# Load order of the norm gain tables at kernel start, and the Vector engine's waits on them

A Trainium2 kernel in raw Bass, reviewed for correctness before it was run.

## The reference

~~~python
import math
import jax, jax.numpy as jnp
from jax import lax
import numpy as np
D_MODEL = 1024
BATCH = 1
SEQ = 256
DEPTH = 2
HEAD_DIM = 64
A_HEADS = D_MODEL // (4 * HEAD_DIM)
A_VDIM = 2 * HEAD_DIM
B_HEADS = D_MODEL // (2 * HEAD_DIM)
C_HEADS = D_MODEL // HEAD_DIM
Q_BLOCK = 128
N_GROUPS = 4
EXPERTS_PER_GROUP = 4
N_EXPERTS = N_GROUPS * EXPERTS_PER_GROUP
TOP_K = 2
D_EXPERT = D_MODEL
MOE_BLOCK = 128
EPS = 1e-6
N_EVEN = (DEPTH + 1) // 2
N_ODD = DEPTH // 2
kernel_name = 'hybrid_diff_stickbreak_fox_hmoe'
def rms_norm(x, g):
    xf = x.astype(jnp.float32)
    y = xf * lax.rsqrt(jnp.mean(xf * xf, axis=-1, keepdims=True) + EPS)
    return (y * g.astype(jnp.float32)).astype(x.dtype)
def to_heads(x, n, d):
    b, s, _ = x.shape
    return x.reshape(b, s, n, d).transpose(0, 2, 1, 3)
def from_heads(x):
    b, h, s, d = x.shape
    return x.transpose(0, 2, 1, 3).reshape(b, s, h * d)
def to_blocks(x):
    b, h, s = x.shape[:3]
    y = x.reshape((b, h, s // Q_BLOCK, Q_BLOCK) + x.shape[3:])
    return jnp.moveaxis(y, 2, 0)
def from_blocks(y):
    y = jnp.moveaxis(y, 0, 2)
    b, h, nb, q = y.shape[:4]
    return y.reshape((b, h, nb * q) + y.shape[4:])
def alibi_slopes(n):
    return np.array([2.0 ** (-8.0 * (i + 1) / n) for i in range(n)], dtype=np.float32)
def diff_attention(q1, q2, k1, k2, v, lam):
    s_len = q1.shape[2]
    scale = HEAD_DIM ** -0.5
    kpos = jnp.arange(s_len)
    slopes = jnp.asarray(alibi_slopes(A_HEADS))
    def block(args):
        qb1, qb2, i = args
        tpos = i * Q_BLOCK + jnp.arange(Q_BLOCK)
        dist = (tpos[:, None] - kpos[None, :]).astype(jnp.float32)
        causal = dist >= 0
        bias = -slopes[:, None, None] * dist
        def probs(qb, k):
            sc = jnp.einsum('bhqd,bhkd->bhqk', qb, k).astype(jnp.float32) * scale + bias
            return jax.nn.softmax(jnp.where(causal, sc, -jnp.inf), axis=-1)
        p = probs(qb1, k1) - lam * probs(qb2, k2)
        return jnp.einsum('bhqk,bhkd->bhqd', p.astype(v.dtype), v)
    nb = s_len // Q_BLOCK
    out = lax.map(block, (to_blocks(q1), to_blocks(q2), jnp.arange(nb)))
    return from_blocks(out)
def stick_breaking_attention(q, k, v):
    s_len = q.shape[2]
    scale = HEAD_DIM ** -0.5
    kpos = jnp.arange(s_len)
    def block(args):
        qb, i = args
        tpos = i * Q_BLOCK + jnp.arange(Q_BLOCK)
        before = tpos[:, None] > kpos[None, :]
        z = jnp.einsum('bhqd,bhkd->bhqk', qb, k).astype(jnp.float32) * scale
        log_beta = jax.nn.log_sigmoid(z)
        log_keep = jnp.where(before, jax.nn.log_sigmoid(-z), 0.0)
        acc = lax.cumsum(log_keep, axis=3, reverse=True) - log_keep
        w = jnp.where(before, jnp.exp(log_beta + acc), 0.0)
        return jnp.einsum('bhqk,bhkd->bhqd', w.astype(v.dtype), v)
    nb = s_len // Q_BLOCK
    out = lax.map(block, (to_blocks(q), jnp.arange(nb)))
    return from_blocks(out)
def forgetting_attention(q, k, v, cum_logf):
    s_len = q.shape[2]
    scale = HEAD_DIM ** -0.5
    kpos = jnp.arange(s_len)
    def block(args):
        qb, fb, i = args
        tpos = i * Q_BLOCK + jnp.arange(Q_BLOCK)
        causal = tpos[:, None] >= kpos[None, :]
        sc = jnp.einsum('bhqd,bhkd->bhqk', qb, k).astype(jnp.float32) * scale
        sc = sc + (fb[..., :, None] - cum_logf[..., None, :])
        p = jax.nn.softmax(jnp.where(causal, sc, -jnp.inf), axis=-1)
        return jnp.einsum('bhqk,bhkd->bhqd', p.astype(v.dtype), v)
    nb = s_len // Q_BLOCK
    out = lax.map(block, (to_blocks(q), to_blocks(cum_logf), jnp.arange(nb)))
    return from_blocks(out)
def even_mixer(h, w_in, q_gain, k_gain, lam_q1, lam_k1, lam_q2, lam_k2, subln_g, w_out, layer):
    b, s, _ = h.shape
    qa = A_HEADS * 2 * HEAD_DIM
    va = A_HEADS * A_VDIM
    qb = B_HEADS * HEAD_DIM
    cuts = list(np.cumsum([qa, qa, va, qb, qb]))
    proj = h @ w_in
    a_q, a_k, a_v, b_q, b_k, b_v = jnp.split(proj, cuts, axis=-1)
    a_q = rms_norm(a_q.reshape(b, s, A_HEADS, 2, HEAD_DIM), q_gain)
    a_k = rms_norm(a_k.reshape(b, s, A_HEADS, 2, HEAD_DIM), k_gain)
    q1 = a_q[..., 0, :].transpose(0, 2, 1, 3)
    q2 = a_q[..., 1, :].transpose(0, 2, 1, 3)
    k1 = a_k[..., 0, :].transpose(0, 2, 1, 3)
    k2 = a_k[..., 1, :].transpose(0, 2, 1, 3)
    lam_init = 0.8 - 0.6 * math.exp(-0.3 * layer)
    f32 = jnp.float32
    lam = (jnp.exp(jnp.sum(lam_q1.astype(f32) * lam_k1.astype(f32)))
           - jnp.exp(jnp.sum(lam_q2.astype(f32) * lam_k2.astype(f32))) + lam_init)
    o_a = diff_attention(q1, q2, k1, k2, to_heads(a_v, A_HEADS, A_VDIM), lam)
    o_a = rms_norm(o_a, subln_g) * (1.0 - lam_init)
    o_b = stick_breaking_attention(to_heads(b_q, B_HEADS, HEAD_DIM),
                                   to_heads(b_k, B_HEADS, HEAD_DIM),
                                   to_heads(b_v, B_HEADS, HEAD_DIM))
    o = jnp.concatenate([from_heads(o_a), from_heads(o_b)], axis=-1)
    return o @ w_out
def odd_mixer(h, w_in, b_f, q_gain, k_gain, w_out):
    b, s, _ = h.shape
    w = C_HEADS * HEAD_DIM
    proj = h @ w_in
    q, k, v, f = jnp.split(proj, [w, 2 * w, 3 * w], axis=-1)
    q = rms_norm(q.reshape(b, s, C_HEADS, HEAD_DIM), q_gain).transpose(0, 2, 1, 3)
    k = rms_norm(k.reshape(b, s, C_HEADS, HEAD_DIM), k_gain).transpose(0, 2, 1, 3)
    v = to_heads(v, C_HEADS, HEAD_DIM)
    log_f = jax.nn.log_sigmoid(f.astype(jnp.float32) + b_f.astype(jnp.float32))
    cum = jnp.cumsum(log_f, axis=1).transpose(0, 2, 1)
    o = forgetting_attention(q, k, v, cum)
    return from_heads(o) @ w_out
def hier_moe(h, w_group, b_group, w_router, b_router, w_gate, w_up, w_down):
    b, s, d = h.shape
    xt = h.reshape(-1, d)
    n = xt.shape[0]
    f32 = jnp.float32
    g_logits = (xt @ w_group).astype(f32) + b_group.astype(f32)
    g_probs = jax.nn.softmax(g_logits, axis=-1)
    g_idx = jnp.argmax(g_logits, axis=-1).astype(jnp.int32)
    g_w = jnp.take_along_axis(g_probs, g_idx[:, None], axis=1)
    e_logits = ((xt @ w_router).astype(f32) + b_router.astype(f32)).reshape(n, N_GROUPS, EXPERTS_PER_GROUP)
    e_in = jnp.take_along_axis(e_logits, g_idx[:, None, None], axis=1)[:, 0]
    top_v, top_i = lax.top_k(e_in, TOP_K)
    top_w = jax.nn.softmax(top_v, axis=-1) * g_w
    expert = g_idx[:, None] * EXPERTS_PER_GROUP + top_i.astype(jnp.int32)
    nk = n * TOP_K
    e_flat = expert.reshape(-1)
    w_flat = top_w.reshape(-1)
    tok_flat = jnp.arange(nk, dtype=jnp.int32) // TOP_K
    order = jnp.argsort(e_flat)
    e_sorted = e_flat[order]
    counts = jnp.bincount(e_flat, length=N_EXPERTS)
    starts = jnp.cumsum(counts) - counts
    padded = (counts + MOE_BLOCK - 1) // MOE_BLOCK * MOE_BLOCK
    pad_ends = jnp.cumsum(padded)
    pad_starts = pad_ends - padded
    dest = pad_starts[e_sorted] + jnp.arange(nk) - starts[e_sorted]
    n_blocks = -(-nk // MOE_BLOCK) + N_EXPERTS
    p = n_blocks * MOE_BLOCK
    tok_buf = jnp.zeros((p,), jnp.int32).at[dest].set(tok_flat[order])
    w_buf = jnp.zeros((p,), f32).at[dest].set(w_flat[order])
    x_buf = xt[tok_buf].reshape(n_blocks, MOE_BLOCK, d)
    blk_e = jnp.searchsorted(pad_ends, jnp.arange(n_blocks) * MOE_BLOCK, side='right')
    blk_e = jnp.minimum(blk_e, N_EXPERTS - 1)
    def expert_block(args):
        xb, e = args
        return (jax.nn.silu(xb @ w_gate[e]) * (xb @ w_up[e])) @ w_down[e]
    y_buf = lax.map(expert_block, (x_buf, blk_e)).reshape(p, d)
    y_buf = y_buf * w_buf[:, None].astype(y_buf.dtype)
    out = jax.ops.segment_sum(y_buf, tok_buf, num_segments=n)
    return out.reshape(b, s, d).astype(h.dtype)
def setup_inputs(seed: int = 0) -> dict:
    key = jax.random.key(seed)
    ks = iter(jax.random.split(key, 32))
    nrm = lambda shape, scale: jax.random.normal(next(ks), shape, jnp.float32) * scale
    gain = lambda shape: 1.0 + nrm(shape, 0.02)
    d = D_MODEL
    return {
        'x': nrm((BATCH, SEQ, d), 1.0),
        'norm_mix_g': gain((DEPTH, d)),
        'norm_ffn_g': gain((DEPTH, d)),
        'ab_w_in': nrm((N_EVEN, d, 3 * d), d ** -0.5),
        'a_q_gain': gain((N_EVEN, HEAD_DIM)),
        'a_k_gain': gain((N_EVEN, HEAD_DIM)),
        'a_lam_q1': nrm((N_EVEN, HEAD_DIM), 0.1),
        'a_lam_k1': nrm((N_EVEN, HEAD_DIM), 0.1),
        'a_lam_q2': nrm((N_EVEN, HEAD_DIM), 0.1),
        'a_lam_k2': nrm((N_EVEN, HEAD_DIM), 0.1),
        'a_subln_g': gain((N_EVEN, A_VDIM)),
        'ab_w_out': nrm((N_EVEN, d, d), d ** -0.5),
        'c_w_in': nrm((N_ODD, d, 3 * d + C_HEADS), d ** -0.5),
        'c_b_f': jax.random.uniform(next(ks), (N_ODD, C_HEADS), jnp.float32, 2.0, 5.0),
        'c_q_gain': gain((N_ODD, HEAD_DIM)),
        'c_k_gain': gain((N_ODD, HEAD_DIM)),
        'c_w_out': nrm((N_ODD, d, d), d ** -0.5),
        'moe_w_group': nrm((DEPTH, d, N_GROUPS), d ** -0.5),
        'moe_b_group': nrm((DEPTH, N_GROUPS), 0.01),
        'moe_w_router': nrm((DEPTH, d, N_EXPERTS), d ** -0.5),
        'moe_b_router': nrm((DEPTH, N_EXPERTS), 0.01),
        'moe_w_gate': nrm((DEPTH, N_EXPERTS, d, D_EXPERT), d ** -0.5),
        'moe_w_up': nrm((DEPTH, N_EXPERTS, d, D_EXPERT), d ** -0.5),
        'moe_w_down': nrm((DEPTH, N_EXPERTS, D_EXPERT, d), D_EXPERT ** -0.5),
    }
def reference(x, norm_mix_g, norm_ffn_g, ab_w_in, a_q_gain, a_k_gain, a_lam_q1, a_lam_k1,
              a_lam_q2, a_lam_k2, a_subln_g, ab_w_out, c_w_in, c_b_f, c_q_gain, c_k_gain,
              c_w_out, moe_w_group, moe_b_group, moe_w_router, moe_b_router, moe_w_gate,
              moe_w_up, moe_w_down):
    for layer in range(DEPTH):
        i = layer // 2
        h = rms_norm(x, norm_mix_g[layer])
        if layer % 2 == 0:
            mix = even_mixer(h, ab_w_in[i], a_q_gain[i], a_k_gain[i], a_lam_q1[i], a_lam_k1[i],
                             a_lam_q2[i], a_lam_k2[i], a_subln_g[i], ab_w_out[i], layer)
        else:
            mix = odd_mixer(h, c_w_in[i], c_b_f[i], c_q_gain[i], c_k_gain[i], c_w_out[i])
        x = x + mix
        h = rms_norm(x, norm_ffn_g[layer])
        x = x + hier_moe(h, moe_w_group[layer], moe_b_group[layer], moe_w_router[layer],
                         moe_b_router[layer], moe_w_gate[layer], moe_w_up[layer], moe_w_down[layer])
    return x
_drawn_inputs = setup_inputs
def setup_inputs(seed=0):
    import zlib
    import numpy as np
    out = dict(_drawn_inputs(seed))
    spreads = {}
    factors = {'a_lam_k2': 3.506,
     'c_q_gain': 8.0,
     'c_k_gain': 5.213,
     'moe_b_group': 4.358,
     'moe_b_router': 5.781}
    for name, (base, spread) in spreads.items():
        noise = np.random.default_rng([zlib.crc32(name.encode()), seed]).standard_normal(out[name].shape)
        drawn = base * np.exp(spread * noise) if base else spread * noise
        out[name] = __import__('jax').numpy.asarray(drawn.astype(out[name].dtype))
    for name, factor in factors.items():
        out[name] = (out[name] * factor).astype(out[name].dtype)
    return out
~~~

## The kernel before

This version passed the check below.

Parts that the change does not touch are left out, as marked.

~~~python
import math
from contextlib import ExitStack
import concourse.bass as bass
from concourse import mybir
F32 = mybir.dt.float32
F32R = mybir.dt.float32r
BF16 = mybir.dt.bfloat16
I32 = mybir.dt.int32
ALU = mybir.AluOpType
ACT = mybir.ActivationFunctionType
AX_X = mybir.AxisListType.X
P = 128
D = 1024
T = 256
NT = T // P
NC = D // P
HALF = D // 2
SUB = NC // 2
COLS = 512
UNITS = 6
UNIT = SUB * D
HD = 64
A_HEADS, B_HEADS, C_HEADS = 4, 8, 16
JOBS = 8
N_GROUPS, PER_GROUP = 4, 4
N_EXPERTS = N_GROUPS * PER_GROUP
NR = N_GROUPS + N_EXPERTS
RING = 8
SPARE = RING
QUAD = 4
QUAD_UNITS = QUAD * UNITS
PLACES = [(SPARE, 0) if i == RING else ((i - (i > RING)) % RING, (i - (i > RING)) // RING)
          for i in range(QUAD_UNITS)]
USES = [sum(1 for s, _ in PLACES if s == slot) for slot in range(RING + 1)]
SLOTS = 64
ROUNDS = T // SLOTS
EPS = 1e-6
NEG = -1e30
SW = 3 * P
LAYERS = 2
LAM_INIT = 0.8 - 0.6 * math.exp(-0.3 * 0)
STEPS = 2 * UNITS
SCALE = HD ** -0.5
ROOTS_EVEN = 5
EVEN_UNITS = [("norm", 0), ("norm", 4), ("v", 0), ("scaled", 8), ("plain", 12), ("v", HALF)]
ODD_UNITS = [("norm", 0), ("norm", 4), ("norm", 8), ("norm", 12), ("v", 0), ("v", HALF)]
PLAN = [EVEN_UNITS, ODD_UNITS]
class LayerSignals:
    def __init__(self, nc, ctx, layer, shared):
        def sem(name):
            return ctx.enter_context(nc.semaphore(f"{name}_{layer}"))
# ... lines 52 to 94 left out
        if layer % 2 == 0:
# ... lines 96 to 99 left out
            self.sub_applied = sem("sub_applied")
        else:
            self.pt_dve = sem("pt_dve")
            self.forget_psum = sem("forget_psum")
# ... lines 104 to 106 left out
def trunk(nc, x, norm_mix_g, norm_ffn_g, ab_w_in, a_q_gain, a_k_gain, a_lam_q1, a_lam_k1, a_lam_q2,
          a_lam_k2, a_subln_g, ab_w_out, c_w_in, c_b_f, c_q_gain, c_k_gain, c_w_out, moe_w_group,
          moe_b_group, moe_w_router, moe_b_router, moe_w_gate, moe_w_up, moe_w_down, out):
    with ExitStack() as ctx:
        def sb(name, shape, dt=F32):
            return ctx.enter_context(nc.sbuf_tensor(name, shape, dt))
        def sem(name):
            return ctx.enter_context(nc.semaphore(name))
# ... lines 115 to 160 left out
        earlier = sb("earlier", [P, PER_GROUP, PER_GROUP])
        gain_mix = sb("gain_mix", [P, LAYERS, NC])
        gain_ffn = sb("gain_ffn", [P, LAYERS, NC])
        g_qk = sb("g_qk", [P, LAYERS, 2])
        g_sub = sb("g_sub", [P, 1])
        lam_in = probs_flat[:, SW:SW + 4 * HD].rearrange("p (a b) -> p a b", a=4)
# ... lines 167 to 170 left out
        b_f = sb("b_f", [96, 1])
        w_rt = sb("w_rt", [P, LAYERS, NC, NR])
        b_rt = sb("b_rt", [P, LAYERS, NR])
        ssq = sb("ssq", [P, 2 * NT])
        root_x = sb("root_x", [P, T])
# ... lines 176 to 178 left out
        nmax = sb("nmax", [P, 2, 4])
        rsum = sb("rsum", [P, 2, 4])
        rinv = sb("rinv", [P, 2, 4])
        forget = [probs_flat[0:96, T * i:T * (i + 1)] for i in range(5)]
        root_parts = probs_flat[0:96, 5 * T:5 * T + T // 2].bitcast(BF16)
        cum = [sb(f"cum{i}", [96, T], BF16) for i in range(3)]
        cum_pos = sb("cum_pos", [96, T], BF16)
        cum_neg = sb("cum_neg", [96, T], BF16)
        fn_high = rounded("fn_high", [P, NT, D], v_at)
        fn_low = rounded("fn_low", [P, NT, D], attention_at)
        v_flat = attention[:, :, :].rearrange("p a b -> p (a b)")[:, NT * D:]
        lg = v_flat[:, 0:NT * NR].rearrange("p (t n) -> p t n", t=NT)
        rt = v_flat[:, 64:64 + 14 * NT * 4].rearrange("p (k t n) -> p k t n", k=14, t=NT)
        picked = v_flat[:, 386:418].rearrange("p (t g e) -> p t g e", t=NT, g=N_GROUPS)
        beats = v_flat[:, 192:256].rearrange("p (k t e) -> p k t e", k=2, t=NT)
        weight_of = v_flat[:, 256:256 + NT * (ROUNDS * N_EXPERTS + 1)].rearrange("p (t e) -> p t e", t=NT)
        chosen_bf = sb("chosen_bf", [P, NT, N_EXPERTS], BF16)
        most = sb("most", [P, 2])
        slot_of = sb("slot_of", [P, NT, ROUNDS * N_EXPERTS + 1])
        last_quads = sb("last_quads", [P, LAYERS], I32)
        qk_flat = qkT[:, :, :].rearrange("p a b -> p (a b)")
        xT = qk_flat[:, 0:512].rearrange("p (s h t) -> p s h t", s=SUB, h=2)
        take = rounded("take", [P, NT, 3 * SLOTS], attention_at + 4 * (NT * D + 512))
        giveT = [qk_flat[:, 1024 + T * i:1024 + T * (i + 1)] for i in range(2)]
        give = qk_flat[:, 768:1024].rearrange("p (t s) -> p t s", t=NT)
        gathered_sb = qk_flat[:, 1536:2048]
        sig = qk_flat[:, 2048:2560]
        hid = qk_flat[:, 2560:3072]
        hidT = qk_flat[:, 3072:3584].rearrange("p (s t) -> p s t", s=SUB)
        y_sb = qk_flat[:, 3584:4096]
        bank = [ctx.enter_context(nc.psum_tensor(f"bank{i}", [P, COLS], F32)) for i in range(8)]
        ACC, GATE, UP, Y, MISC = bank[0:4], bank[4], bank[5], bank[6], bank[7]
        O_BANK, SUM_BANK = bank[6], bank[7]
        pool_step = sem("pool_step")
        consts_made = sem("consts_made")
        act_step = sem("act_step")
        dve_step = sem("dve_step")
        x_loaded = sem("x_loaded")
        gains_loaded = sem("gains_loaded")
        params_loaded = sem("params_loaded")
        router_loaded = sem("router_loaded")
        forget_loaded = sem("forget_loaded")
        forget_zeroed = sem("forget_zeroed")
        tables_made = sem("tables_made")
        lam_sums = sem("lam_sums")
        lam_exp = sem("lam_exp")
        out_stored = sem("out_stored")
        wout_loaded = sem("wout_loaded")
        logits_psum = sem("logits_psum")
        rt_shift = sem("rt_shift")
        rt_exp = sem("rt_exp")
        rt_gap = sem("rt_gap")
        rt_gap_exp = sem("rt_gap_exp")
        chosen = sem("chosen")
        squares_summed = sem("squares_summed")
        slots_ready = sem("slots_ready")
        tokens_high = sem("tokens_high")
        tokens_low_made = sem("tokens_low_made")
        rows_high = sem("rows_high")
        rows_low = sem("rows_low")
        rank_psum = sem("rank_psum")
        shared = {name: sem(name) for name in (
            "rsq_in", "rsq_guess", "hn_ready", "w_high", "w_low",
            "out_psum", "x_mixed", "ht_psum", "ht_ready")}
        layers = []
        for i in range(LAYERS):
            layers.append(LayerSignals(nc, ctx, i, shared))
        CONSTS = 20
        GAINS, PARAMS = 16 * 8, 16 * 13
        ROUTER, FORGET, WIN = 16 * 12, 16 * 9, 16 * 2
        w_in = [ab_w_in[0], c_w_in[0]]
        w_out = [ab_w_out[0], c_w_out[0]]
        norm_steps = [sum(2 for k, _ in units if k == "norm") for units in PLAN]
        SUBLN = 4
        def is_b(layer, job):
            return layer == 0 and job >= A_HEADS
        def score_banks(layer, j):
            first = (2, 4, 0)[(j - A_HEADS) % 3] if is_b(layer, j) else 2 + 2 * (j % 2)
            return bank[first:first + 2]
        def rows(w):
            return w.rearrange("(h p s) n -> h p s n", h=2, s=SUB)
        def whole(layer, u):
            return layer == 0 and u == 0
        def split(layer, u):
            return u if layer == 0 else UNITS - 1 + u + 1
        def win_view(u):
            return ring[u][:, :].rearrange("p (c n) -> p c n", c=NC)
        def wout_view(h):
            return ring[UNITS + h][:, :].rearrange("p (c n) -> p c n", n=D)
        def expert_rhs(u, s, half):
            return ring[u][:, s * D + HALF * half:s * D + HALF * (half + 1)]
        def maps_before(layer, job):
            return job + max(0, job - A_HEADS) if layer == 0 else 2 * job
        def roots_before(layer, which):
            names = ("mix", "qk") + (("sub",) if layer == 0 else ()) + ("ffn0", "ffn1")
            return names.index(which) + 1 + ROOTS_EVEN * layer
        def place(k, u):
            return PLACES[UNITS * k + u]
        def turns(quad, k):
            return quad * QUAD + k
        def used(s, quad, k, u):
            slot, lap = place(k, u)
            return s.unit_used[slot], quad * USES[slot] + (lap + 1)
        def spread_by(layer, j):
            groups, first = norm_steps[layer], max(norm_steps[layer] + 2, STEPS - norm_steps[layer])
            return max(0, -(-groups * (j - first + 1) // (STEPS - first)))
        def spread(column, shape):
            return column.to_broadcast(shape)
        def by_chunk(normed, t, h, s):
            return normed[:, t, HALF * h:HALF * (h + 1)].rearrange("p (q s) -> p s q", s=SUB)[:, s, :]
        def gains(table, layer, h, n):
            g = table[:, layer, SUB * h:SUB * (h + 1)]
            return g.rearrange("p (c a) -> p c a", a=1).to_broadcast([P, SUB, n])
        def map_cols(i):
            return slice(0, P) if i == 0 else slice(P, SW)
        block = ctx.enter_context(nc.Block())
        @block.sync
        def _(sp):
            for t in range(NT):
                sp.dma_start(x_sb[:, t, :], x[0, t * P:(t + 1) * P, :]).then_inc(x_loaded, 16)
            def load(dst, src, signal):
                sp.dma_start(dst, src).then_inc(signal, 16)
            def load_win(layer, u):
                for h in range(2):
                    sp.dma_start(win_view(u)[:, SUB * h:SUB * (h + 1), :],
                                 rows(w_in[layer])[h, :, :, COLS * u:COLS * (u + 1)]
                                 ).then_inc(layers[layer].unit_loaded[u], 16)
            def load_wout(layer):
                for h in range(2):
                    sp.dma_start(wout_view(h), w_out[layer].rearrange("(h c p) n -> h p c n", h=2,
                                                                      p=P)[h]
                                 ).then_inc(wout_loaded, 16)
            def load_unit(layer, slot, u, e):
                w = (moe_w_gate, moe_w_up, moe_w_down)[u // 2][layer]
                src = w[bass.ds(e, 1)].rearrange("e (h p s) n -> (e h) p (s n)", h=2, s=SUB)[u % 2]
                sp.dma_start(ring[slot][:, :], src).then_inc(layers[layer].unit_loaded[slot], 16)
            load_win(0, 0)
            for i in range(LAYERS):
                for g, dst in ((norm_mix_g, gain_mix), (norm_ffn_g, gain_ffn)):
                    for h in range(2):
                        load(dst[:, i, SUB * h:SUB * (h + 1)],
                             g[i].rearrange("(h p s) -> h p s", h=2, s=SUB)[h], gains_loaded)
            for u in range(1, UNITS):
                load_win(0, u)
            for i, (q, k) in enumerate(((a_q_gain, a_k_gain), (c_q_gain, c_k_gain))):
                for j, g in enumerate((q, k)):
                    for m in range(2):
                        load(g_qk[HD * m:HD * (m + 1), i, j:j + 1],
                             g[0].rearrange("(p a) -> p a", a=1), params_loaded)
            load(g_sub[:, :], a_subln_g[0].rearrange("(p a) -> p a", a=1), params_loaded)
            for j, g in enumerate((a_lam_q1, a_lam_k1, a_lam_q2, a_lam_k2)):
                load(lam_in[:, j, :], g[0].partition_broadcast(P), params_loaded)
            for i in range(LAYERS):
                load(b_rt[:, i, 0:N_GROUPS], moe_b_group[i].partition_broadcast(P), router_loaded)
                load(b_rt[:, i, N_GROUPS:NR], moe_b_router[i].partition_broadcast(P), router_loaded)
                for w, c, n in ((moe_w_group, 0, N_GROUPS), (moe_w_router, N_GROUPS, N_EXPERTS)):
                    for h in range(2):
                        load(w_rt[:, i, SUB * h:SUB * (h + 1), c:c + n], rows(w[i])[h],
                             router_loaded)
            sp.wait_ge(forget_zeroed, 2)
            for g in range(3):
                load(b_f[32 * g:32 * g + C_HEADS, :], c_b_f[0].rearrange("(p a) -> p a", a=1),
                     forget_loaded)
                for h in range(2):
                    load(wf3[:, SUB * h:SUB * (h + 1), 32 * g:32 * g + C_HEADS],
                         rows(c_w_in[0])[h, :, :, 3 * D:3 * D + C_HEADS], forget_loaded)
            for layer in range(LAYERS):
                s = layers[layer]
                for u in range(UNITS):
                    sp.wait_ge(s.proj_psum, 2 * u + 2)
                    load_unit(layer, u, u, 0)
                load_wout(layer)
                sp.wait_ge(s.out_psum, 4 * layer + 4)
                for slot in range(UNITS, RING):
                    load_unit(layer, slot, slot - UNITS, 1)
                sp.wait_ge(logits_psum, layer + 1)
                load_unit(layer, SPARE, RING - UNITS, 1)
                sp.wait_ge(slots_ready, layer + 1)
                last_quad = sp.value_load(last_quads[0:1, layer:layer + 1],
                                          min_val=N_EXPERTS // QUAD - 1,
                                          max_val=ROUNDS * N_EXPERTS // QUAD - 1)
                with sp.Fori(0, last_quad) as quad:
                    first = (quad & (N_EXPERTS // QUAD - 1)) * QUAD
                    next_first = ((quad + 1) & (N_EXPERTS // QUAD - 1)) * QUAD
                    for i in [*range(RING + 1, QUAD_UNITS), *range(RING + 1)]:
                        slot, lap = PLACES[i]
                        k, u = i // UNITS, i % UNITS
                        if i > RING:
                            sp.wait_ge(s.unit_used[slot], quad * USES[slot] + lap)
                        else:
                            sp.wait_ge(s.unit_used[slot], quad * USES[slot] + USES[slot])
                        sp.nop(nofuse=True)
                        load_unit(layer, slot, u, (first if i > RING else next_first) + k)
                for i in range(RING + 1, QUAD_UNITS):
                    slot, lap = PLACES[i]
                    sp.wait_ge(s.unit_used[slot], last_quad * USES[slot] + lap)
                    load_unit(layer, slot, i % UNITS, N_EXPERTS - QUAD + i // UNITS)
                if layer + 1 < LAYERS:
                    for u in range(UNITS):
                        sp.wait_ge(s.unit_used[u], last_quad * USES[u] + USES[u])
                        load_win(layer + 1, u)
            for q in range(4):
                sp.wait_ge(layers[-1].moe_out, q + 1)
                t, h = q // 2, q % 2
                sp.dma_start(out[0, t * P:(t + 1) * P, HALF * h:HALF * (h + 1)],
                             x_sb[:, t, HALF * h:HALF * (h + 1)]).then_inc(out_stored, 16)
            sp.wait_ge(out_stored, 64)
        @block.gpsimd
        def _(pool):
            steps = [0]
            def own(ins):
                steps[0] += 1
                ins.then_inc(pool_step, 1)
                pool.wait_ge(pool_step, steps[0])
            made_before = [0]
            def made(ins):
                made_before[0] += 1
                ins.then_inc(consts_made, 1)
                pool.wait_ge(consts_made, made_before[0])
            def select(out_ap, in_ap, pattern, cmp, base, mult, fill):
# ... lines 399 to 437 left out
        def _(act):
# ... lines 439 to 508 left out
            def output(layer, j):
# ... lines 510 to 512 left out
                if layer == 0 and j < A_HEADS:
                    act.wait_ge(s.o_ready, j + 1)
                    act.activation(o_squares[:, j, :], oT[:, j, :], ACT.Square
                                   ).then_inc(s.o_squared, 1)
            for layer in range(LAYERS):
                s = layers[layer]
                for t in range(NT):
                    if layer == 0:
                        act.wait_ge(x_loaded, 16 * NT)
                    else:
                        act.wait_ge(layers[layer - 1].moe_out, 2 * (t + 1))
                    sum_squares(s, t)
# ... lines 525 to 560 left out
                    if 1 <= i < JOBS + 1:
                        second(layer, i - 1)
                    if i >= 2:
                        output(layer, i - 2)
                    if layer == 0 and i == JOBS:
                        root_guess(s, roots_before(layer, "sub"), 32, 0, T)
                for t in range(NT):
                    for h in range(2):
                        act.wait_ge(s.x_mixed, 4 * layer + 2 * t + h + 1)
                        act.activation(qk_flat[:, HALF * h:HALF * (h + 1)],
                                       x_sb[:, t, HALF * h:HALF * (h + 1)], ACT.Square,
                                       accum_out=ssq[:, 2 * t + h:2 * t + h + 1]
                                       ).then_inc(squares_summed, 1)
                    root_guess(s, roots_before(layer, f"ffn{t}"), P, t, t + 1, 1.0 / D)
                    act.wait_ge(s.hn_ready, 4 * layer + NT + t + 1)
                    act.activation(fn_high[:, t, :], x_sb[:, t, :], ACT.Copy,
                                   scale=root_y[:, t:t + 1]).then_inc(rows_high, 1)
                act.wait_ge(rt_shift, layer + 1)
                act.activation(rt[:, 2], rt[:, 1], ACT.Exp).then_inc(rt_exp, 1)
                def leave_gathered(n):
                    act.wait_ge(s.gathered, n)
                    act.activation(gathered_sb, MISC[:, :], ACT.Copy).then_inc(s.gather_out, 1)
                leave_gathered(1)
                act.wait_ge(rt_gap, layer + 1)
                act.activation(rt[:, 12, :, 1:2], rt[:, 12, :, 0:1], ACT.Exp).then_inc(rt_gap_exp, 1)
                act.wait_ge(slots_ready, layer + 1)
                last_quad = act.value_load(last_quads[0:1, layer:layer + 1],
                                          min_val=N_EXPERTS // QUAD - 1,
                                          max_val=ROUNDS * N_EXPERTS // QUAD - 1)
                with act.Fori(0, last_quad + 1) as quad:
                    for k in range(QUAD):
                        now, after = turns(quad, k + 1), turns(quad, k + 2)
                        act.wait_ge(*used(s, quad, k, 1))
                        act.activation(sig, GATE[:, :], ACT.Exp, scale=-1.0).then_inc(s.gate_exp, 1)
                        leave_gathered(after)
                        act.wait_ge(s.giveT_psum, now)
                        act.activation(giveT[k % 2], GATE[:, 0:T], ACT.Copy).then_inc(s.giveT_ready, 1)
                        act.wait_ge(*used(s, quad, k, 5))
                        act.activation(y_sb, Y[:, :], ACT.Copy).then_inc(s.y_ready, 1)
        @block.vector
        def _(dve):
            steps = [0]
            def own(ins):
                steps[0] += 1
                ins.then_inc(dve_step, 1)
                dve.wait_ge(dve_step, steps[0])
            ts, tt, stt = nc.vector.tensor_scalar, nc.vector.tensor_tensor, nc.vector.scalar_tensor_tensor
            def root(s, n, src, r, c0, c1, count):
                xs, ys, tmp = root_x[0:r, c0:c1], root_y[0:r, c0:c1], root_t[0:r, c0:c1]
                ts(xs, src, 1.0 / count, EPS, ALU.mult, ALU.add).then_inc(s.rsq_in, 1)
                dve.wait_ge(s.rsq_guess, n)
                own(stt(tmp, xs, -0.5, ys, ALU.mult, ALU.mult))
                own(tt(tmp, tmp, ys, ALU.mult))
                return stt(ys, tmp, 1.5, ys, ALU.add, ALU.mult)
            def leave_transposed(layer, n, table, groups, first_bank):
                s = layers[layer]
                for g in groups:
                    t, h = g // 2, g % 2
                    dve.wait_ge(s.ht_psum, 8 * layer + 4 * n + g + 1)
                    tt(hT[:, SUB * h:SUB * (h + 1), P * t:P * (t + 1)],
                       bank[first_bank + g][:, :].rearrange("p (c t) -> p c t", c=SUB),
                       gains(table, layer, h, P), ALU.mult).then_inc(s.ht_ready, 1)
            def mix_norm(layer):
                s = layers[layer]
                dve.wait_ge(squares_summed, 3 * NT * layer + NT)
                own(root(s, roots_before(layer, "mix"), ssq[:, 0:NT], P, 0, NT, D))
                for t in range(NT):
                    ts(hn[:, t, :], x_sb[:, t, :], root_y[:, t:t + 1], None, ALU.mult
                       ).then_inc(s.hn_ready, 1)
                if layer == 0:
                    dve.wait_ge(gains_loaded, GAINS)
                leave_transposed(layer, 0, gain_mix, range(4), 2)
            def mixed_and_normed(layer):
                s = layers[layer]
                def add(q):
                    dve.wait_ge(s.out_psum, 4 * layer + q + 1)
                    xq = x_sb[:, q // 2, HALF * (q % 2):HALF * (q % 2 + 1)]
                    tt(xq, bank[2 + q][:, :], xq, ALU.add).then_inc(s.x_mixed, 1)
                def norm(t):
                    xs, ys, tmp = root_x[:, t:t + 1], root_y[:, t:t + 1], root_t[:, t:t + 1]
                    dve.wait_ge(squares_summed, 3 * NT * layer + NT + 2 * (t + 1))
                    stt(xs, ssq[:, 2 * t:2 * t + 1], D * EPS, ssq[:, 2 * t + 1:2 * t + 2], ALU.add,
                        ALU.add).then_inc(s.rsq_in, 1)
                    dve.wait_ge(s.rsq_guess, roots_before(layer, f"ffn{t}"))
                    own(stt(tmp, xs, -0.5 / D, ys, ALU.mult, ALU.mult))
                    own(tt(tmp, tmp, ys, ALU.mult))
                    stt(ys, tmp, 1.5, ys, ALU.add, ALU.mult).then_inc(s.hn_ready, 1)
                def low(t):
                    dve.wait_ge(s.hn_ready, 4 * layer + NT + t + 1)
                    dve.wait_ge(rows_high, NT * layer + t + 1)
                    stt(fn_low[:, t, :], x_sb[:, t, :], root_y[:, t:t + 1],
                        fn_high[:, t, :].bitcast(F32), ALU.mult, ALU.subtract).then_inc(rows_low, 1)
                add(0)
                add(1)
                norm(0)
                low(0)
                for t in range(NT):
                    for side in (0, 2):
                        ts(take[:, t, SLOTS * side:SLOTS * (side + 1)], slot_id[:, 0, :], -1.0, None,
                           ALU.is_equal)
                add(2)
                leave_transposed(layer, 1, gain_ffn, (0, 1), 0)
                add(3)
                leave_transposed(layer, 1, gain_ffn, (2, 3), 0)
                norm(1)
                return low
            def make_tables():
                dve.wait_ge(params_loaded, PARAMS)
                dve.wait_ge(consts_made, CONSTS)
                tt(earlier[:, :, :], desc4[:, :].rearrange("p (a j) -> p a j", a=1).to_broadcast(
                    [P, PER_GROUP, PER_GROUP]),
                   desc4[:, :].rearrange("p (e a) -> p e a", a=1).to_broadcast([P, PER_GROUP, PER_GROUP]),
                   ALU.is_gt)
                own(ts(g_qk[:, :, 0:1], g_qk[:, :, 0:1], SCALE, None, ALU.mult))
                own(ts(g_sub[:, :], g_sub[:, :], 1.0 - LAM_INIT, None, ALU.mult))
                for m in range(2):
                    last = tt(lam_prod[:, m, :], lam_in[:, 2 * m, :], lam_in[:, 2 * m + 1, :], ALU.mult)
                own(last)
                nc.vector.tensor_reduce(lam_s[:, 0:2], lam_prod, AX_X, ALU.add).then_inc(lam_sums, 1)
                for h in range(A_HEADS):
                    slope = 2.0 ** (-8.0 * (h + 1) / A_HEADS)
                    stt(bias_a[:, h, :], dist, -slope, mask_causal[:, :], ALU.mult, ALU.add
                        ).then_inc(tables_made, 1)
                dve.wait_ge(lam_exp, 1)
                own(tt(neg_lam[:, :], lam_s[:, 3:4], lam_s[:, 2:3], ALU.subtract))
                own(ts(neg_lam[:, :], neg_lam[:, :], -LAM_INIT, None, ALU.add))
            def first(layer, j):
                s = layers[layer]
                if is_b(layer, j):
                    return
                for m in range(2):
                    slot = 2 * (j % 2) + m
                    dve.wait_ge(s.scores_psum, 2 * j + m + 1)
                    for i in range(NT):
                        k = 2 * m + i
                        last = nc.vector.tensor_reduce(nmax[:, j % 2, k:k + 1],
                                                       score_banks(layer, j)[m][:, map_cols(i)],
                                                       AX_X, ALU.max,
                                                       negate=True)
                    last.then_inc(s.max_ready, 1)
            def second(layer, j):
                s = layers[layer]
                slot = 2 * (j % 2)
                if is_b(layer, j):
                    dve.wait_ge(s.b_ln, j - A_HEADS + 1)
                    for m in range(2):
                        z = pT[:, slot + m, :]
                        own(stt(z, score_banks(layer, j)[m][:, 0:SW], 0.0, z, ALU.max, ALU.add))
                        diagonal = z.rearrange("p (b k) -> p b k", b=3)[:, 0:3:2, :]
                        tt(diagonal, diagonal,
                           strict[:, :].rearrange("p (a k) -> p a k", a=1).to_broadcast([P, 2, P]),
                           ALU.mult).then_inc(s.p_ready, 1)
                    return
                dve.wait_ge(s.exp_done, 2 * j + 2)
                own(nc.vector.reciprocal(rinv[:, j % 2, :], rsum[:, j % 2, :]))
                if layer == 0:
                    own(ts(rinv[:, j % 2, 2:4], rinv[:, j % 2, 2:4], neg_lam[:, :], None, ALU.mult))
                    for i in range(NT):
                        p1 = probs[:, slot, map_cols(i)]
                        last = ts(p1, p1, rinv[:, j % 2, i:i + 1], None, ALU.mult)
                    own(last)
                    for i in range(NT):
# ... lines 723 to 872 left out
            def leave_tokens(layer, n):
                g = gain_ffn[:, layer, :].rearrange("p (h s a) -> p s h a", h=2, a=1)
                dve.wait_ge(layers[layer].xt_psum, n)
                tt(xT, MISC[:, :].rearrange("p (s h t) -> p s h t", s=SUB, h=2),
# ... lines 877 to 879 left out
            nc.vector.memset(slot_of[:, :, ROUNDS * N_EXPERTS:], -1.0).then_inc(forget_zeroed, 1)
            for layer in range(LAYERS):
                s = layers[layer]
                mix_norm(layer)
# ... lines 884 to 888 left out
                for j in range(STEPS):
                    kind, at = PLAN[layer][j // 2]
                    to_split = j // 2 + 1 if j % 2 == 0 and j // 2 + 1 < UNITS else None
                    if to_split and j > 0:
                        weights_low(layer, to_split)
                    for g in range(spread_by(layer, j - 1), spread_by(layer, j)):
                        dve.wait_ge(s.root_spread, g + 1)
                        is_k = 1 if 2 * g >= spreads else 0
                        q2 = qkT[:, 2 * g:2 * g + 2, :].rearrange("p a b -> p (a b)")
                        stt(q2, q2, g_qk[:, layer, is_k:is_k + 1], bank[2 + g % 4][:, :],
                            ALU.mult, ALU.mult).then_inc(s.root_applied, 1)
                    dve.wait_ge(s.proj_psum, j + 1)
                    if kind == "v":
                        dst = v_sb[:, j % 2, at:at + COLS]
                    else:
                        c = at + 2 * (j % 2)
                        dst = qkT[:, c:c + 2, :].rearrange("p a b -> p (a b)")
                    if kind == "scaled":
                        ts(dst, bank[j % 2][:, :], SCALE, None, ALU.mult).then_inc(s.proj_out, 1)
                    else:
                        nc.vector.tensor_copy(dst, bank[j % 2][:, :]).then_inc(s.proj_out, 1)
                    if to_split and j == 0:
                        weights_low(layer, to_split)
# ... lines 912 to 979 left out
        def _(pe):
            mm = nc.tensor.matmul
            def tokens_across(layer, n, groups, first_bank):
                s = layers[layer]
                for g in groups:
                    t, h = g // 2, g % 2
                    if n == 0:
                        pe.wait_ge(s.hn_ready, 4 * layer + t + 1)
                    else:
                        pe.wait_ge(s.x_mixed, 4 * layer + g + 1)
                    for c in range(SUB):
# ... lines 991 to 993 left out
            def scores(layer, j):
                s = layers[layer]
                banks = score_banks(layer, j)
                if layer == 0:
                    cq, ck = (j, A_HEADS + j) if j < A_HEADS else (4 + j, 8 + j)
                else:
                    cq, ck = j, JOBS + j
                if is_b(layer, j) and j == A_HEADS + 2:
# ... lines 1002 to 1039 left out
            def across(layer, j):
                s = layers[layer]
                n = maps_before(layer, j)
                for m in range(maps_before(layer, j + 1) - n):
# ... lines 1044 to 1054 left out
                    if j >= 1:
                        pe.wait_ge(s.pt_dve if m else s.pt_act, j)
                    for k in range(3):
                        last = nc.tensor.transpose(bank[m][:, P * k:P * (k + 1)],
                                                   probs[:, slot, P * k:P * (k + 1)], ident[:, :])
                    last.then_inc(s.t_psum, 1)
            def weighted_values(layer, j):
                s = layers[layer]
                if is_b(layer, j):
                    pe.wait_ge(s.exp_done, 2 * j + 2)
                else:
                    pe.wait_ge(s.pt_act, j + 1)
                    if layer == 1:
                        pe.wait_ge(s.pt_dve, j + 1)
                if j >= 1:
                    pe.wait_ge(s.o_ready, j)
                source = probs if is_b(layer, j) else pT
                slot = 2 * (j % 2)
                if layer == 0 and j < A_HEADS:
                    heads = [(slice(0, P), P * j, P)]
                else:
                    at = HALF + P * (j - A_HEADS) if layer == 0 else P * j
                    heads = [(slice(HD * m, HD * (m + 1)), at + HD * m, HD) for m in range(2)]
                for k in range(NT):
                    for m, (r, col, n) in enumerate(heads):
                        w = source[:, slot + m, 0:T] if k == 0 else source[:, slot + m, T:SW]
                        last = mm(O_BANK[r, P * k:T], v_sb[:, k, col:col + n], w, start=(k == 0),
                                  stop=(k == NT - 1), skip_group_check=True)
# ... lines 1083 to 1087 left out
            pe.wait_ge(consts_made, 1)
            for layer in range(LAYERS):
                s = layers[layer]
                tokens_across(layer, 0, range(4), 2)
# ... lines 1092 to 1112 left out
                for j in range(STEPS):
# ... lines 1114 to 1122 left out
                    if whole(layer, u):
                        pe.wait_ge(s.unit_loaded[u], WIN)
                        products = [(win_view(u), hT)]
                    else:
                        pe.wait_ge(s.w_high, 2 * split(layer, u))
                        pe.wait_ge(tokens_high, 2 * layer + 2)
                    for n, (w, x_part) in enumerate(products):
# ... lines 1130 to 1133 left out
                        final = n == len(products) - 1
                        for half in range(1 if kind == "v" else 2):
                            for c in range(NC):
                                if kind == "v":
# ... lines 1138 to 1156 left out
                if layer == 1:
                    pe.wait_ge(s.cum_ready, 1)
                else:
                    pe.wait_ge(tables_made, A_HEADS)
                pe.wait_ge(s.root_applied, normed)
# ... lines 1162 to 1234 left out
                def two_halves(b, left, quad, turn, units):
                    for h, u in enumerate(units):
                        slot, lap = place(turn, u)
                        pe.wait_ge(s.unit_loaded[slot], quad * (USES[slot] * 16)
                                   + ((WIN if slot < UNITS else 0) + 16 * (lap + 1)))
                        for k in range(SUB):
                            for half in range(2):
# ... lines 1242 to 1290 left out
INPUTS = ["x", "norm_mix_g", "norm_ffn_g", "ab_w_in", "a_q_gain", "a_k_gain", "a_lam_q1", "a_lam_k1",
# ... lines 1292 to 1294 left out
def kernel(**inputs):
# ... lines 1296 to 1300 left out
    for name in INPUTS:
        a = np.ascontiguousarray(inputs[name])
        arrays[f"in_{name}"] = a
        args.append(nc.dram_tensor(f"in_{name}", a.shape, mybir.dt.from_np(a.dtype),
                                   kind="ExternalInput").ap())
    args.append(nc.dram_tensor("out_0", (1, T, D), F32, kind="ExternalOutput").ap())
# ... lines 1307 to 1310 left out
~~~

## The change

The first layer's mixer gains are now fetched ahead of the first projection weights. The other gain tables are fetched later, behind the remaining projection weights and the small parameters. The Vector engine can then scale the first transposed tokens as soon as the two small loads it needs are in, without waiting for all eight gain loads. The full count is awaited before the feed-forward gains are first used and again before the second layer's mixer gains.

~~~diff
--- before.py
+++ after.py
@@ -244,8 +244,9 @@
         for i in range(LAYERS):
             layers.append(LayerSignals(nc, ctx, i, shared))
         CONSTS = 20
         GAINS, PARAMS = 16 * 8, 16 * 13
+        FIRST_GAINS = 16 * 2
         ROUTER, FORGET, WIN = 16 * 12, 16 * 9, 16 * 2
         w_in = [ab_w_in[0], c_w_in[0]]
         w_out = [ab_w_out[0], c_w_out[0]]
         norm_steps = [sum(2 for k, _ in units if k == "norm") for units in PLAN]
@@ -311,22 +312,25 @@
             def load_unit(layer, slot, u, e):
                 w = (moe_w_gate, moe_w_up, moe_w_down)[u // 2][layer]
                 src = w[bass.ds(e, 1)].rearrange("e (h p s) n -> (e h) p (s n)", h=2, s=SUB)[u % 2]
                 sp.dma_start(ring[slot][:, :], src).then_inc(layers[layer].unit_loaded[slot], 16)
+            def load_gains(g, dst, i):
+                for h in range(2):
+                    load(dst[:, i, SUB * h:SUB * (h + 1)],
+                         g[i].rearrange("(h p s) -> h p s", h=2, s=SUB)[h], gains_loaded)
+            load_gains(norm_mix_g, gain_mix, 0)
             load_win(0, 0)
-            for i in range(LAYERS):
-                for g, dst in ((norm_mix_g, gain_mix), (norm_ffn_g, gain_ffn)):
-                    for h in range(2):
-                        load(dst[:, i, SUB * h:SUB * (h + 1)],
-                             g[i].rearrange("(h p s) -> h p s", h=2, s=SUB)[h], gains_loaded)
             for u in range(1, UNITS):
                 load_win(0, u)
             for i, (q, k) in enumerate(((a_q_gain, a_k_gain), (c_q_gain, c_k_gain))):
                 for j, g in enumerate((q, k)):
                     for m in range(2):
                         load(g_qk[HD * m:HD * (m + 1), i, j:j + 1],
                              g[0].rearrange("(p a) -> p a", a=1), params_loaded)
             load(g_sub[:, :], a_subln_g[0].rearrange("(p a) -> p a", a=1), params_loaded)
+            load_gains(norm_ffn_g, gain_ffn, 0)
+            for g, dst in ((norm_mix_g, gain_mix), (norm_ffn_g, gain_ffn)):
+                load_gains(g, dst, 1)
             for j, g in enumerate((a_lam_q1, a_lam_k1, a_lam_q2, a_lam_k2)):
                 load(lam_in[:, j, :], g[0].partition_broadcast(P), params_loaded)
             for i in range(LAYERS):
                 load(b_rt[:, i, 0:N_GROUPS], moe_b_group[i].partition_broadcast(P), router_loaded)
@@ -626,10 +630,9 @@
                 own(root(s, roots_before(layer, "mix"), ssq[:, 0:NT], P, 0, NT, D))
                 for t in range(NT):
                     ts(hn[:, t, :], x_sb[:, t, :], root_y[:, t:t + 1], None, ALU.mult
                        ).then_inc(s.hn_ready, 1)
-                if layer == 0:
-                    dve.wait_ge(gains_loaded, GAINS)
+                dve.wait_ge(gains_loaded, GAINS if layer else FIRST_GAINS)
                 leave_transposed(layer, 0, gain_mix, range(4), 2)
             def mixed_and_normed(layer):
                 s = layers[layer]
                 def add(q):
@@ -649,8 +652,9 @@
                     dve.wait_ge(s.hn_ready, 4 * layer + NT + t + 1)
                     dve.wait_ge(rows_high, NT * layer + t + 1)
                     stt(fn_low[:, t, :], x_sb[:, t, :], root_y[:, t:t + 1],
                         fn_high[:, t, :].bitcast(F32), ALU.mult, ALU.subtract).then_inc(rows_low, 1)
+                dve.wait_ge(gains_loaded, GAINS)
                 add(0)
                 add(1)
                 norm(0)
                 low(0)
~~~

## The check

The check is the build for the chip, then a run in the instruction-level simulator with its race detector on. The run must end, and the outputs must be finite and agree with the reference within bounds. The ways it can end:

A. it passes
B. a data race: two accesses to the same memory (SBUF, PSUM or DRAM) that nothing orders, a PSUM bank conflict among them
C. a semaphore race: a wait that different increments can meet, or an increment or clear that is not ordered with a wait and can change what the wait sees
D. deadlock or hang: instructions wait on each other for ever, whether the build finds the cycle, the simulator stops, or the run times out
E. NaN or inf turns up in an output or on the way
F. wrong values: finite, but they differ from the reference by more than the check allows
G. a read of memory that was never written or still holds another tile's data, or an access out of bounds
H. the build refuses the kernel: no space, an operand or instruction that the hardware rules do not allow, or a check of the builder such as low-precision accumulation
I. the chip stops the program with an error

## The review, before the run

**What moved.** `load_gains` issues the same eight gain DMAs as before, all adding 16 to `gains_loaded`. The order is now:
- x (2 DMAs)
- `norm_mix_g[0]` (2)
- projection units 0 to 5 (12)
- q/k gains and `g_sub` (9 on `params_loaded`)
- `norm_ffn_g[0]` (2), then both tables of layer 1 (4)
- the lambda vectors and the router tables

**Counts.** The eight DMAs add 128, which equals `GAINS = 16 * 8`. `params_loaded` still gets 8 + 1 + 4 = 13 DMAs. Router and forget counts are unchanged.

**Deadlock.** All gain DMAs are issued before SP's first blocking line, `sp.wait_ge(forget_zeroed, 2)`. Every DVE wait on `gains_loaded` can therefore be met. Safe.

**Destinations.** `gain_mix` and `gain_ffn` are their own SBUF tensors, and each slice is written once with an unchanged access pattern. No reuse hazard.

**Feed-forward gains.** In the code shown they are read in `leave_transposed(layer, 1, gain_ffn, ...)` and `leave_tokens`. In layer 0 the former follows the new `dve.wait_ge(gains_loaded, GAINS)` at the top of the body of `mixed_and_normed`. A wait for 128 can only be met by all eight DMAs. Safe.

**Layer 1 mixer gains.** `GAINS if layer else FIRST_GAINS` gives 128. Safe.

**Layer 0 mixer gains: least trust.** DVE waits for `gains_loaded >= 32`, then reads all of `gain_mix[:, 0, :]` in `leave_transposed(layer, 0, gain_mix, range(4), 2)`. The author means the 32 to come from the two `norm_mix_g[0]` DMAs. The same semaphore also receives 96 from six later gain DMAs.

Nothing holds those six back until DVE has passed its wait. SP goes from `load_gains(norm_mix_g, gain_mix, 0)` through the weight and parameter loads to `load_gains(norm_ffn_g, gain_ffn, 0)` without any wait. DVE reaches its own wait only after x has landed, ACT has summed squares, the root chain is done and two `hn` writes are issued.

Issue order on SP's queue does not supply the missing order. The Trainium skill's DMA page says completion is not FIFO per issuing engine. A DMA's 16 is made of separate +1s, or of an immediate 16 − k from the sequencer plus k late ones. The page warns that a shared semaphore can reach its threshold through a later DMA's early increments.

For example, the two wanted DMAs stand at 15 each, and one later gain DMA has contributed 2. The total is 15 + 15 + 2 = 32, so DVE proceeds while one share of each wanted half is still missing. The 12 large weight DMAs in between make this unlikely in time, but they order nothing.

The old code had one wait, `dve.wait_ge(gains_loaded, GAINS)`, for everything ever added, so no substitution was possible. The rest of the visible kernel keeps that discipline. ACT waits `16 * NT` on `x_loaded` even for tile 0. `params_loaded` is awaited in full. A slot's `unit_loaded` is not incremented again until the `unit_used` wait for its previous contents. The new 32 is the only visible wait below the sum of its in-flight DMAs. A detector that asks whether other increments can satisfy a wait should reject it. A separate semaphore for the first two DMAs would close the hole.

**Values.** In the simulated timing the first two tiny DMAs should land long before DVE reads. Wrong values, NaN or an unwritten read are unlikely to show first. The arithmetic is untouched.

**Build.** Only DMAs of existing shapes and ordinary waits are used. Nothing new should be refused.

Chances: A 17%, B 6%, C 72%, D 1%, E 1%, F 1%, G 1%, H 1%, I 0%.

Forecast: C

## The result

The version failed with a semaphore race.

~~~text
SemaphoreRace: SP (I-91) increments semaphore 105:gains_loaded from 32 to 48 and is not ordered after DVE (I-1232)'s wait for it >= 32, which can be met by SP (I-68) (incremented it to 16), SP (I-69) (incremented it to 32) and also by SP (I-69) (incremented it to 32) and this update: on hardware the wait may pass after either.
~~~

## The repair

A later version passed the same check. Against the failing version:

~~~diff
--- before.py
+++ after.py
@@ -208,18 +208,19 @@
         y_sb = qk_flat[:, 3584:4096]
         bank = [ctx.enter_context(nc.psum_tensor(f"bank{i}", [P, COLS], F32)) for i in range(8)]
         ACC, GATE, UP, Y, MISC = bank[0:4], bank[4], bank[5], bank[6], bank[7]
         O_BANK, SUM_BANK = bank[6], bank[7]
         pool_step = sem("pool_step")
         consts_made = sem("consts_made")
         act_step = sem("act_step")
         dve_step = sem("dve_step")
         x_loaded = sem("x_loaded")
+        first_gains = sem("first_gains")
         gains_loaded = sem("gains_loaded")
         params_loaded = sem("params_loaded")
         router_loaded = sem("router_loaded")
         forget_loaded = sem("forget_loaded")
         forget_zeroed = sem("forget_zeroed")
         tables_made = sem("tables_made")
         lam_sums = sem("lam_sums")
         lam_exp = sem("lam_exp")
         out_stored = sem("out_stored")
@@ -238,20 +239,19 @@
         rows_low = sem("rows_low")
         rank_psum = sem("rank_psum")
         shared = {name: sem(name) for name in (
             "rsq_in", "rsq_guess", "hn_ready", "w_high", "w_low",
             "out_psum", "x_mixed", "ht_psum", "ht_ready")}
         layers = []
         for i in range(LAYERS):
             layers.append(LayerSignals(nc, ctx, i, shared))
         CONSTS = 20
-        GAINS, PARAMS = 16 * 8, 16 * 13
-        FIRST_GAINS = 16 * 2
+        FIRST_GAINS, GAINS, PARAMS = 16 * 2, 16 * 6, 16 * 13
         ROUTER, FORGET, WIN = 16 * 12, 16 * 9, 16 * 2
         w_in = [ab_w_in[0], c_w_in[0]]
         w_out = [ab_w_out[0], c_w_out[0]]
         norm_steps = [sum(2 for k, _ in units if k == "norm") for units in PLAN]
         SUBLN = 4
         def is_b(layer, job):
             return layer == 0 and job >= A_HEADS
         def score_banks(layer, j):
             first = (2, 4, 0)[(j - A_HEADS) % 3] if is_b(layer, j) else 2 + 2 * (j % 2)
@@ -307,35 +307,35 @@
             def load_wout(layer):
                 for h in range(2):
                     sp.dma_start(wout_view(h), w_out[layer].rearrange("(h c p) n -> h p c n", h=2,
                                                                       p=P)[h]
                                  ).then_inc(wout_loaded, 16)
             def load_unit(layer, slot, u, e):
                 w = (moe_w_gate, moe_w_up, moe_w_down)[u // 2][layer]
                 src = w[bass.ds(e, 1)].rearrange("e (h p s) n -> (e h) p (s n)", h=2, s=SUB)[u % 2]
                 sp.dma_start(ring[slot][:, :], src).then_inc(layers[layer].unit_loaded[slot], 16)
-            def load_gains(g, dst, i):
+            def load_gains(g, dst, i, signal):
                 for h in range(2):
                     load(dst[:, i, SUB * h:SUB * (h + 1)],
-                         g[i].rearrange("(h p s) -> h p s", h=2, s=SUB)[h], gains_loaded)
-            load_gains(norm_mix_g, gain_mix, 0)
+                         g[i].rearrange("(h p s) -> h p s", h=2, s=SUB)[h], signal)
+            load_gains(norm_mix_g, gain_mix, 0, first_gains)
             load_win(0, 0)
             for u in range(1, UNITS):
                 load_win(0, u)
             for i, (q, k) in enumerate(((a_q_gain, a_k_gain), (c_q_gain, c_k_gain))):
                 for j, g in enumerate((q, k)):
                     for m in range(2):
                         load(g_qk[HD * m:HD * (m + 1), i, j:j + 1],
                              g[0].rearrange("(p a) -> p a", a=1), params_loaded)
             load(g_sub[:, :], a_subln_g[0].rearrange("(p a) -> p a", a=1), params_loaded)
-            load_gains(norm_ffn_g, gain_ffn, 0)
+            load_gains(norm_ffn_g, gain_ffn, 0, gains_loaded)
             for g, dst in ((norm_mix_g, gain_mix), (norm_ffn_g, gain_ffn)):
-                load_gains(g, dst, 1)
+                load_gains(g, dst, 1, gains_loaded)
             for j, g in enumerate((a_lam_q1, a_lam_k1, a_lam_q2, a_lam_k2)):
                 load(lam_in[:, j, :], g[0].partition_broadcast(P), params_loaded)
             for i in range(LAYERS):
                 load(b_rt[:, i, 0:N_GROUPS], moe_b_group[i].partition_broadcast(P), router_loaded)
                 load(b_rt[:, i, N_GROUPS:NR], moe_b_router[i].partition_broadcast(P), router_loaded)
                 for w, c, n in ((moe_w_group, 0, N_GROUPS), (moe_w_router, N_GROUPS, N_EXPERTS)):
                     for h in range(2):
                         load(w_rt[:, i, SUB * h:SUB * (h + 1), c:c + n], rows(w[i])[h],
                              router_loaded)
@@ -625,19 +625,21 @@
                        bank[first_bank + g][:, :].rearrange("p (c t) -> p c t", c=SUB),
                        gains(table, layer, h, P), ALU.mult).then_inc(s.ht_ready, 1)
             def mix_norm(layer):
                 s = layers[layer]
                 dve.wait_ge(squares_summed, 3 * NT * layer + NT)
                 own(root(s, roots_before(layer, "mix"), ssq[:, 0:NT], P, 0, NT, D))
                 for t in range(NT):
                     ts(hn[:, t, :], x_sb[:, t, :], root_y[:, t:t + 1], None, ALU.mult
                        ).then_inc(s.hn_ready, 1)
-                dve.wait_ge(gains_loaded, GAINS if layer else FIRST_GAINS)
+                dve.wait_ge(first_gains, FIRST_GAINS)
+                if layer > 0:
+                    dve.wait_ge(gains_loaded, GAINS)
                 leave_transposed(layer, 0, gain_mix, range(4), 2)
             def mixed_and_normed(layer):
                 s = layers[layer]
                 def add(q):
                     dve.wait_ge(s.out_psum, 4 * layer + q + 1)
                     xq = x_sb[:, q // 2, HALF * (q % 2):HALF * (q % 2 + 1)]
                     tt(xq, bank[2 + q][:, :], xq, ALU.add).then_inc(s.x_mixed, 1)
                 def norm(t):
                     xs, ys, tmp = root_x[:, t:t + 1], root_y[:, t:t + 1], root_t[:, t:t + 1]
~~~

## Which parts matter

Each of these was run through the same check:

- only the part of the repair at lines 217 to 217 (from `gains_loaded = sem("gains_loaded")`) of the failing version: failed with a semaphore race, as before
- only the part of the repair at lines 247 to 248 (from `GAINS, PARAMS = 16 * 8, 16 * 13`) of the failing version: failed with a semaphore race, as before
- the repair without its part at lines 247 to 248 (from `GAINS, PARAMS = 16 * 8, 16 * 13`) of the failing version: deadlocked ("DeadlockException: Deadlock detected! / simulate(): machine quiescent with 52 timeline(s) still parked — deadlock: /   core 0 I-138: parked on SemWait { wait: SyncWait { sync_type: semaphore, id: 134, ant_name: Some("out_psum"), wait_mode: sem_ge_imm, wait_value: Some(4), wait_reg: None }, receive_overhead_ns: 0 }")
- the repair without its part at lines 634 to 634 (from `dve.wait_ge(gains_loaded, GAINS if layer else FIRST_GAINS)`) of the failing version: failed with a semaphore race ("SemaphoreRace: DVE (I-1232) waits for semaphore $106 gains_loaded >= 32, which can be met by SP (I-91) (incremented it to 16), SP (I-92) (incremented it to 32) and also by SP (I-95) (incremented it to 80), SP (I-96) (incremented it to 96): on hardware the wait may pass after either.")

## Why

**The fault.** The change makes a partial wait on a semaphore that eight DMAs share. In layer 0 the Vector engine runs `dve.wait_ge(gains_loaded, GAINS if layer else FIRST_GAINS)` with `FIRST_GAINS = 16 * 2`. It then reads `gain_mix` for layer 0 in `leave_transposed(layer, 0, gain_mix, range(4), 2)`. The 32 is meant to come from the two DMAs of `load_gains(norm_mix_g, gain_mix, 0)`. Six later DMAs add 16 each to the same `gains_loaded`, and SP issues them without waiting for anything.

**The message.** I-68 and I-69 bring the count to 16 and 32, so they are the two wanted DMAs. Counting on from I-69, with one instruction per DMA:
- I-70 to I-81: twelve weight loads
- I-82 to I-89: eight q/k gain loads
- I-90: `g_sub`
- I-91: the first half of `load_gains(norm_ffn_g, gain_ffn, 0)`

That I-91 takes the count from 32 to 48 in the simulated order. It is "not ordered after" I-1232's wait. I-69 plus I-91 also make 32, with I-68 still outstanding. The wait can therefore pass without one wanted half, and that is the race reported. The old single wait for 128 needed all eight DMAs, so no other set could meet it.

**The repair.** The first two DMAs get their own semaphore, `first_gains`. Its total is 32, so the wait for 32 can be met only by both. The other six stay on `gains_loaded`, whose total is now 96, and `GAINS` becomes `16 * 6`. Every wait on these two semaphores is for the full sum. This is a cure and does more than quiet the checker, because the wait now proves that the data read after it has landed.

**What the part runs decide.**
- The line at 217 alone only declares a semaphore: same race.
- Lines 247 to 248 alone lower `GAINS` to 96, but all eight DMAs still share one semaphore: same race.
- Without 247 to 248, `GAINS` stays 128 while `gains_loaded` can reach only 96. The wait at the top of the body of `mixed_and_normed` in layer 0 can never be met, and the run deadlocks.
- Without the part at 634, layer 0 still waits for 32 on `gains_loaded`, which now counts only other tables. The tool shows I-91 and I-92, or I-95 and I-96, meeting it. None of these loads layer 0's `gain_mix`.

So the constants and the new wait are both needed. The `load_gains` signal argument was not run on its own. By the code it is what separates the increments.

Inside the new wait, `dve.wait_ge(first_gains, FIRST_GAINS)` is already satisfied in layer 1. The `if layer > 0` wait for `GAINS` asks for a count that layer 0's `mixed_and_normed` wait has already required, if that call precedes it; the call site is left out. Dropping either for layer 1: not run. Moving the loads has nothing wrong in itself, since the repair keeps the new order.

**Not settled.** In the deadlock run, the one timeline printed is parked on `out_psum` at 4. That is SP's wait after `load_wout` in layer 0. The Vector engine's unmeetable wait comes before `add(0)` in its own code. How that stop keeps `out_psum` below 4 lies in lines left out.

## On a chip

It could do harm: the Trainium skill's DMA page says completion is not FIFO per issuing engine and that a shared semaphore can reach its threshold through a later DMA's early completions, with stale data measured on trn2 in one program. Here part of layer 0's `gain_mix` could be read before it lands and give wrong normalised tokens. Twelve large weight DMAs stand between, so it would probably be rare; no chip run is shown.

## The review in hindsight

The review was right, at 72%. The deciding step was to list every DMA that adds to `gains_loaded` and ask what holds the six later ones back: "SP goes from `load_gains(norm_mix_g, gain_mix, 0)` through the weight and parameter loads to `load_gains(norm_ffn_g, gain_ffn, 0)` without any wait." It then refused to count issue order on one queue as order. The fix it named, a separate semaphore for the first two DMAs, is the one that passed.

One supporting line is inexact. It says a slot's `unit_loaded` "is not incremented again until the `unit_used` wait for its previous contents". The first refill of slots 0 to 5 is held by `sp.wait_ge(s.proj_psum, 2 * u + 2)`. The conclusion for those slots does not change.

Its 15 + 15 + 2 example is finer than the tool's case, which swaps whole increments of 16. Both rest on the same missing order.

## What to carry to other kernels

When a change replaces a wait for a semaphore's full total by a smaller one, list every increment that can be in flight at that moment. If another set of them also reaches the number, the wait does not prove that the data wanted has landed, even when all the DMAs come from one queue. Give the early group its own semaphore. Then recompute the total of the old one in every wait that uses it: here a stale total of 128 against 96 deadlocked.
